# A change to a kernel

A Trainium2 kernel in raw Bass. Each change is traced through the code before it is run; then its result is given, and at the end why.

## The inputs

From the reference program:

~~~python
D_MODEL = 1024
BATCH = 1
SEQ = 1024
DEPTH = 1
CHUNK = 64
Q_BLOCK = 2 * CHUNK
D_MIX = D_MODEL
ATTN_HEADS = 8
HEAD_DIM = 64
D_ATTN = ATTN_HEADS * HEAD_DIM
D_CONV = D_MIX - D_ATTN
CONV_WIDTH = 3
N_EXPERTS = 32
TOP_K = 4
D_EXPERT = D_MODEL
SWIGLU_LIMIT = 7.0
SWIGLU_ALPHA = 1.702
MOE_BLOCK = 128
N_MOD = 6
EPS = 1e-6
SPLITS = (D_ATTN, 2 * D_ATTN, 3 * D_ATTN, 3 * D_ATTN + ATTN_HEADS,
          3 * D_ATTN + ATTN_HEADS + D_CONV, 3 * D_ATTN + ATTN_HEADS + 2 * D_CONV)
D_IN_PROJ = 3 * D_ATTN + ATTN_HEADS + 3 * D_CONV
kernel_name = "hybrid_fox_shortconv_moe_adaln"
_drawn_inputs = setup_inputs
def setup_inputs(seed: int = 0) -> dict:
    key = jax.random.key(seed)
    ks = jax.random.split(key, 20)
    L, D = DEPTH, D_MODEL
    nrm = jax.random.normal
    return {
        "x": nrm(ks[0], (BATCH, SEQ, D), jnp.float32),
        "c": nrm(ks[1], (BATCH, D), jnp.float32),
        "w_ada": nrm(ks[2], (L, D, N_MOD * D), jnp.float32) * (0.5 * D ** -0.5),
        "b_ada": nrm(ks[3], (L, N_MOD * D), jnp.float32) * 0.01,
        "norm1_w": 1.0 + 0.1 * nrm(ks[4], (L, D), jnp.float32),
        "w_in": nrm(ks[5], (L, D, D_IN_PROJ), jnp.float32) * D ** -0.5,
        "b_forget": 3.0 + 0.5 * nrm(ks[6], (L, ATTN_HEADS), jnp.float32),
        "q_norm_w": 1.0 + 0.1 * nrm(ks[7], (L, HEAD_DIM), jnp.float32),
        "k_norm_w": 1.0 + 0.1 * nrm(ks[8], (L, HEAD_DIM), jnp.float32),
        "conv_w": nrm(ks[9], (L, CONV_WIDTH, D_CONV), jnp.float32) * CONV_WIDTH ** -0.5,
        "attn_out_norm_w": 1.0 + 0.1 * nrm(ks[10], (L, D_ATTN), jnp.float32),
        "conv_out_norm_w": 1.0 + 0.1 * nrm(ks[11], (L, D_CONV), jnp.float32),
        "w_out": nrm(ks[12], (L, D_MIX, D), jnp.float32) * D_MIX ** -0.5,
        "norm2_w": 1.0 + 0.1 * nrm(ks[13], (L, D), jnp.float32),
        "w_router": nrm(ks[14], (L, D, N_EXPERTS), jnp.float32) * D ** -0.5,
        "b_router": nrm(ks[15], (L, N_EXPERTS), jnp.float32) * 0.01,
        "w_gate_up": nrm(ks[16], (L, N_EXPERTS, D, 2 * D_EXPERT), jnp.float32) * D ** -0.5,
        "b_gate_up": nrm(ks[17], (L, N_EXPERTS, 2 * D_EXPERT), jnp.float32) * 0.01,
        "w_down": nrm(ks[18], (L, N_EXPERTS, D_EXPERT, D), jnp.float32) * D_EXPERT ** -0.5,
        "b_down": nrm(ks[19], (L, N_EXPERTS, D), jnp.float32) * 0.01,
    }
def setup_inputs(seed=0):
    import zlib
    import numpy as np
    out = dict(_drawn_inputs(seed))
    spreads = {}
    factors = {'b_ada': 3.027,
     'q_norm_w': 3.563,
     'k_norm_w': 3.945,
     'b_router': 6.101,
     'b_gate_up': 29.273,
     'b_down': 35.677}
    for name, (base, spread) in spreads.items():
        noise = np.random.default_rng([zlib.crc32(name.encode()), seed]).standard_normal(out[name].shape)
        drawn = base * np.exp(spread * noise) if base else spread * noise
        out[name] = __import__('jax').numpy.asarray(drawn.astype(out[name].dtype))
    for name, factor in factors.items():
        out[name] = (out[name] * factor).astype(out[name].dtype)
    return out
~~~

## The kernel

This version passes the check below. Parts that the changes do not touch are left out, as marked.

~~~python
import math
from contextlib import ExitStack
import concourse.bass as bass
from concourse import mybir
ALU = mybir.AluOpType
ACT = mybir.ActivationFunctionType
AX_X = mybir.AxisListType.X
F32 = mybir.dt.float32
F32R = mybir.dt.float32r
BF16 = mybir.dt.bfloat16
I32 = mybir.dt.int32
U32 = mybir.dt.uint32
P = 128
# ... lines 14 to 16 left out
    def __init__(self, eng, sem, start=0):
        self.eng, self.sem, self.start, self.n = eng, sem, start, 0
# ... lines 19 to 25 left out
        def sem(name):
            self.held.append(nc.alloc_semaphore(name=name))
            return self.held[-1]
# ... lines 29 to 35 left out
def shared(nc, ctx, a):
    s = Shared()
    s.T, s.D = a["x"].shape[1], a["x"].shape[2]
    s.NT, s.KT = s.T // P, s.D // P
    s.H, s.HD = a["b_forget"].shape[1], a["q_norm_w"].shape[1]
    s.DA, s.DC = s.H * s.HD, a["conv_w"].shape[2]
# ... lines 42 to 44 left out
    s.HALF = 512
    assert s.T == s.D == 1024 and s.DA == s.DC == 512 and s.HD == 64 and s.E == 32
# ... lines 47 to 53 left out
    s.extq_d = dram("extq_d", [s.H, 4, s.T], F32)
    s.extk_d = dram("extk_d", [s.H, 4, s.T], F32)
    s.acc_d = dram("acc_d", [s.T + P, s.D], F32)
    s.topw_d = dram("topw_d", [s.T * s.TOPK + P, 1], F32)
    s.xn_d = dram("xn_d", [s.T, s.D], F32)
    s.list_d = dram("list_d", [s.E * s.T, 3], I32)
    s.ident = sb("ident", [P, P], F32)
    s.eps = sb("eps", [P, 1], F32)
    s.ones_row = sb("ones_row", [1, P], F32)
    s.csilu = sb("csilu", [P, s.KT], F32)
    s.topw_all = sb("topw_all", [P, s.NT, s.TOPK], F32)
    s.table = sb("table", [1, 2, s.E + 1], I32)
    s.gate2 = sb("gate2", [P, s.D], F32)
    s.mask = sb("mask", [P, P], F32R)
    s.ident_r = sb("ident_r", [P, P], F32R)
    s.psum = ctx.enter_context(nc.psum_tensor("psum", [P, 8, 512], F32))
    return s
def project_block(nc, s, a):
    T, D, NT, KT, CT, H, HALF = s.T, s.D, s.NT, s.KT, s.CT, s.H, s.HALF
    SW = 256
    PIECE = 2
    NP = KT // PIECE
    psum = s.psum
    DA, DC = s.DA, s.DC
    NADA = 2 * D // SW
    f0 = 3 * DA
    g0 = f0 + H
    slabs = []
    for base, kind in ((0, "q"), (DA, "k")):
        slabs += [(kind, base + j * SW, SW, j * SW // P) for j in range(DA // SW)]
    slabs += [("v", 2 * DA + j * SW, SW, j) for j in range(DA // SW)]
    slabs += [("f", f0, P, 0)]
    for j in range(DC // SW):
        for off, kind in ((DC, "gc"), (2 * DC, "u"), (0, "gb")):
            slabs += [(kind, g0 + off + j * SW, SW, j * SW // P)]
    units = []
    for j, (kind, col, w, t0) in enumerate(slabs):
# ... lines 91 to 97 stand in the diff
        mine = units[n][1] in ON_ACT
        return mine, sum((u[1] in ON_ACT) == mine for u in units[:n + 1])
    with ExitStack() as ctx:
        def sb(name, shape, dt, stack=ctx):
            return stack.enter_context(nc.sbuf_tensor(name, shape, dt))
        sem = s.semaphores(nc)
        raw = [s.slab[:, :, i * SW:(i + 1) * SW] for i in range(2)]
        whi = [sb(f"a_whi{i}", [P, KT, SW], F32R) for i in range(2)]
        wlo = [sb(f"a_wlo{i}", [P, KT, SW], F32R) for i in range(2)]
        hhi = sb("a_hhi", [P, KT, T], F32R)
        hlo = sb("a_hlo", [P, KT, T], F32R)
        h32 = [sb(f"a_h32_{i}", [P, HALF], F32) for i in range(2)]
        qraw = [sb(f"a_qraw{i}", [P, HALF], F32) for i in range(2)]
        sq = [sb(f"a_sq{i}", [P, HALF], F32) for i in range(2)]
        rstd = [sb(f"a_rstd{i}", [P, HALF], F32) for i in range(2)]
        stage = [sb(f"a_stage{i}", [P, HALF], F32) for i in range(2)]
        vst = [sb(f"a_vst{i}", [P, SW], F32) for i in range(2)]
        cT, ce = sb("a_cT", [P, KT], F32), sb("a_ce", [P, 2 * KT], F32)
        n1w = sb("a_n1w", [P, KT], F32)
        brow = sb("a_brow", [1, 2 * D], F32)
        mod_row = [sb(f"a_modrow{i}", [1, SW], F32) for i in range(2)]
        shift1, gain1 = sb("a_shift1", [P, KT], F32), sb("a_gain1", [P, KT], F32)
        qkw = sb("a_qkw", [P, 2], F32)
        bf = sb("a_bf", [H, 1], F32)
        cvw = sb("a_cvw", [P, 3, CT], F32)
        cnw = sb("a_cnw", [P, CT], F32)
        ss, rs = sb("a_ss", [P, NT], F32), sb("a_rs", [P, 2 * NT], F32)
        headmean = sb("a_headmean", [P, P], F32)
        chanmean = sb("a_chanmean", [P, P], F32)
        nolist = sb("a_nolist", [P, s.E * T // P, 3], I32)
        with ExitStack() as early:
            xin = sb("a_xin", [P, NT, D], F32, early)
        ucv = [sb(f"a_ucv{i}", [P, T + 2], F32) for i in range(2)]
        fz, fa, fe = (sb(f"a_f{i}", [H, HALF], F32) for i in "zae")
        cum = sb("a_cum", [H, T], F32)
# ... lines 133 to 138 stand in the diff
        csilu_e, csilu_ok = sem("a_csilu_e"), sem("a_csilu_ok")
        ada_mm, modrow_ok, cols_mm, mod_ok = sem("a_ada_mm"), sem("a_modrow_ok"), sem("a_cols_mm"), sem("a_mod_ok")
        squares, xnorm = sem("a_squares"), sem("a_xnorm")
        hT_mm, h32_ok, hhi_ok, hlo_ok = sem("a_hT_mm"), sem("a_h32_ok"), sem("a_hhi_ok"), sem("a_hlo_ok")
        whi_ok, wlo_ok = sem("a_whi_ok"), sem("a_wlo_ok")
        unit_mm, ev_act, ev_dve = sem("a_unit_mm"), sem("a_ev_act"), sem("a_ev_dve")
        sq_ok, ms_mm, rstd_ok, qn_ok = sem("a_sq_ok"), sem("a_ms_mm"), sem("a_rstd_ok"), sem("a_qn_ok")
        q_st = [sem(f"a_q_st{i}") for i in range(2)]
        v_st = [sem(f"a_v_st{i}") for i in range(2)]
        fz_ok, fe_ok, fl_ok, ext_ok, ext_st = sem("a_fz_ok"), sem("a_fe_ok"), sem("a_fl_ok"), sem("a_ext_ok"), sem("a_ext_st")
        ylast, csq_ok, cms_mm = sem("a_ylast"), sem("a_csq_ok"), sem("a_cms_mm")
        xrs_ok = sem("a_xrs_ok")
        dve_own, pool_own = sem("a_dve_own"), sem("a_pool_own")
        nolist_st = sem("a_nolist_st")
        qk_units = [n for n, u in enumerate(units) if u[1] in "qk"]
        v_units = [n for n, u in enumerate(units) if u[1] == "v"]
        NQK, NV = len(qk_units), len(v_units)
        def store_q(eng, k):
            j, kind, _, h, tile = units[qk_units[k]]
            dst = s.qT_d if kind == "q" else s.kT_d
            eng.wait_ge(qn_ok, k + 1)
            eng.dma_start(dst[tile * P:(tile + 1) * P, h * HALF:(h + 1) * HALF], stage[k % 2][:, :]
                          ).then_inc(q_st[k % 2], 16)
        def conv_square(eng, y):
            eng.wait_ge(csq_ok, y + 1)
            nc.tensor.matmul(psum[:, 6 + y % 2, :], chanmean[:, :], sq[y % 2][:, :], start=(y < 2),
                             stop=(y >= 2 * CT - 2), skip_group_check=True).then_inc(cms_mm, 1)
        def mod_columns(eng, r):
            eng.wait_ge(modrow_ok, r + 1)
            for q in range(SW // P):
                mm = nc.tensor.matmul(psum[:, 4, r * (SW // P) + q:r * (SW // P) + q + 1],
                                      mod_row[r % 2][:, q * P:(q + 1) * P], s.ones_row[:, 0:1],
                                      start=True, stop=True)
            mm.then_inc(cols_mm, 1)
        with nc.Block() as block:
            @block.sync
            def _(sp):
                sp.dma_start(cT[:, :], a["c"].rearrange("a (k p) -> p (a k)", p=P)).then_inc(c_in, 16)
                for r in range(NADA):
                    if r >= 2:
                        sp.wait_ge(ada_mm, r - 1)
                    sp.dma_start(raw[r % 2][:, :, :],
                                 a["w_ada"][0].rearrange("(k p) n -> p k n", p=P)[:, :, r * SW:(r + 1) * SW]
                                 ).then_inc(ada_in[r % 2], 16)
                for j, (_, col, w, _) in enumerate(slabs):
                    if j < 2:
                        sp.wait_ge(ada_mm, NADA - 1 + j)
                    else:
                        sp.wait_ge(wlo_ok, NP * (j - 1))
                    sp.dma_start(raw[j % 2][:, :, 0:w],
                                 a["w_in"][0].rearrange("(k p) n -> p k n", p=P)[:, :, col:col + w]
                                 ).then_inc(slab_in[j % 2], 16)
            @block.gpsimd
            def _(pool):
                own = Chain(pool, pool_own)
                own.link(nc.gpsimd.memset(s.ident[:, :], 0.0))
                own.link(nc.gpsimd.affine_select(out=s.ident[:, :], in_=s.ident[:, :], compare_op=ALU.not_equal,
                                                 fill=1.0, base=0, pattern=[[-1, P]], channel_multiplier=1))
                own.link(nc.gpsimd.memset(headmean[:, :], 0.0))
                for h in range(2):
                    own.link(nc.gpsimd.memset(headmean[64 * h:64 * h + 64, 64 * h:64 * h + 64], 1.0 / s.HD))
                own.link(nc.gpsimd.memset(chanmean[:, :], 1.0 / DC))
                own.link(nc.gpsimd.memset(nolist[:, :, :], 0))
                for c, base in ((1, T), (2, s.TOPK * T)):
                    own.link(nc.gpsimd.iota(nolist[:, :, c:c + 1].rearrange("p (a n) c -> p a (n c)", n=P),
                                            pattern=[[0, s.E * T // P // P], [1, P]], base=base,
                                            channel_multiplier=0))
# ... lines 206 to 211 stand in the diff
                        pool.wait_ge(ms_mm, k - 1)
                    pool.wait_ge(ev_act, evacuated(n)[1])
                    nc.gpsimd.tensor_tensor(sq[k % 2][:, :], qraw[k % 2][:, :], qraw[k % 2][:, :],
                                            ALU.mult).then_inc(sq_ok, 1)
                    if k >= 2:
                        store_q(pool, k - 2)
                store_q(pool, NQK - 2)
                store_q(pool, NQK - 1)
                for m, n in enumerate(v_units):
                    j, _, _, i, t0 = units[n]
                    pool.wait_ge(ev_act, evacuated(n)[1])
                    pool.dma_start(s.v_d[i * P:(i + 1) * P, t0 * SW:(t0 + 1) * SW], vst[m % 2][:, :]
                                   ).then_inc(v_st[m % 2], 16)
                pool.wait_ge(hT_mm, 16)
                own.link(nc.gpsimd.memset(pone[:, :], 1.0))
                own.link(nc.gpsimd.memset(mone[:, :], -1.0))
                for i in range(2):
                    own.link(nc.gpsimd.memset(ucv[i][:, 0:2], 0.0))
                pool.sem_inc(consts, 1)
                pool.wait_ge(ext_ok, 2)
                for r, (qs, ks) in enumerate(((chi, pone), (clo, pone), (mone, chi), (mone, clo))):
                    for dst, src in ((s.extq_d, qs), (s.extk_d, ks)):
                        v = src[:, :].bitcast(F32) if src in (chi, clo) else src[:, :]
                        pool.dma_start(dst[:, r, :], v).then_inc(ext_st, 16)
                for k in range(2 * CT):
                    ct, h = k // 2, k % 2
                    pool.wait_ge(ylast, k + 1)
                    if k >= 2:
                        pool.wait_ge(cms_mm, k - 1)
                    nc.gpsimd.tensor_tensor(sq[k % 2][:, :], s.convn[:, ct, h * HALF:(h + 1) * HALF],
                                            s.convn[:, ct, h * HALF:(h + 1) * HALF], ALU.mult).then_inc(csq_ok, 1)
                pool.wait_ge(ext_st, 16 * 8)
                pool.wait_ge(nolist_st, 16)
                for i in range(2):
                    pool.wait_ge(q_st[i], 16 * NQK // 2)
                    pool.wait_ge(v_st[i], 16 * NV // 2)
            @block.scalar
            def _(act):
                for i in range(2):
# ... lines 251 to 265 stand in the diff
                    act.wait_ge(x_in[i // 4], 16)
                    if i >= 1:
                        act.wait_ge(squares, i)
                    nc.scalar.activation(s.convn[:, 0, :], xin[:, i, :], ACT.Square,
                                         accum_out=ss[:, i:i + 1]).then_inc(squares, 1)
                    if i % 4 == 3:
                        act.wait_ge(squares, i + 1)
                        act.wait_ge(consts, 1)
                        nc.scalar.activation(rs[:, i - 3:i + 1], ss[:, i - 3:i + 1], ACT.Sqrt, bias=s.eps[:, :],
                                             scale=1.0 / D).then_inc(xrs_ok, 1)
                def split_hi(j):
                    w = slabs[j][2]
                    act.wait_ge(slab_in[j % 2], 16 * (j // 2 + 1))
                    if j >= 2:
                        act.wait_ge(unit_mm, last_unit[j - 2] + 1)
                    for q in range(NP):
                        nc.scalar.activation(whi[j % 2][:, PIECE * q:PIECE * (q + 1), 0:w],
                                             raw[j % 2][:, PIECE * q:PIECE * (q + 1), 0:w],
                                             ACT.Copy).then_inc(whi_ok, 1)
                for u in range(2):
                    for kt in range(KT):
                        n = KT * u + kt
                        act.wait_ge(h32_ok, n + 1)
                        nc.scalar.activation(hhi[:, kt, u * HALF:(u + 1) * HALF], h32[n % 2][:, :],
                                             ACT.Copy).then_inc(hhi_ok, 1)
                    split_hi(u)
                def root(k, bank):
                    if k >= 2:
                        act.wait_ge(qn_ok, k - 1)
                    nc.scalar.activation(rstd[k % 2][:, :], psum[:, bank + k % 2, :], ACT.Sqrt,
                                         bias=s.eps[:, :]).then_inc(rstd_ok, 1)
                k = m = 0
                for n, (j, kind, ct, h, tile) in enumerate(units):
                    if n and units[n - 1][0] != j and 1 <= j < len(slabs) - 1:
                        split_hi(j + 1)
                    act.wait_ge(unit_mm, n + 1) if kind in ON_ACT or kind == "f" else None
                    src = psum[:, n % 4, :]
                    if kind in "qk":
                        if k >= 2:
                            act.wait_ge(qn_ok, k - 1)
                        nc.scalar.activation(qraw[k % 2][:, :], src, ACT.Copy).then_inc(ev_act, 1)
                        k += 1
                    elif kind == "v":
                        if m >= 2:
                            act.wait_ge(v_st[m % 2], 16 * (m // 2))
                        nc.scalar.activation(vst[m % 2][:, :], src[:, 0:SW], ACT.Copy).then_inc(ev_act, 1)
                        m += 1
                    elif kind == "gc":
                        act.wait_ge(squares, NT)
                        nc.scalar.activation(s.convn[:, tile, h * HALF:(h + 1) * HALF], src,
                                             ACT.Copy).then_inc(ev_act, 1)
                    elif kind == "f":
                        act.wait_ge(fz_ok, 3 * h + 3)
                        nc.scalar.activation(fe[:, :], fa[:, :], ACT.Exp, scale=-1.0).then_inc(fe_ok, 1)
                        act.wait_ge(fe_ok, 2 * h + 1)
                        nc.scalar.activation(fa[:, :], fe[:, :], ACT.Ln, bias=1.0).then_inc(fe_ok, 1)
                    if n and units[n - 1][1] in "qk":
                        act.wait_ge(ms_mm, n)
                        root(n - 1, 4)
                for h in range(2):
                    act.wait_ge(cms_mm, 2 * CT - 1 + h)
                    root(NQK + h, 6)
            @block.vector
            def _(dve):
                own = Chain(dve, dve_own)
                dve.wait_ge(csilu_e, 1)
                own.link(nc.vector.tensor_scalar(ce[:, KT:2 * KT], ce[:, 0:KT], 1.0, None, ALU.add))
                own.link(nc.vector.reciprocal(ce[:, 0:KT], ce[:, KT:2 * KT]))
                nc.vector.tensor_tensor(s.csilu[:, :], cT[:, :], ce[:, 0:KT], ALU.mult).then_inc(csilu_ok, 1)
                def xn(i):
                    if i % 4 == 0:
                        dve.wait_ge(xrs_ok, i // 4 + 1)
                        own.link(nc.vector.reciprocal(rs[:, NT + i:NT + i + 4], rs[:, i:i + 4]))
                    nc.vector.tensor_scalar(xin[:, i, :], xin[:, i, :], rs[:, NT + i:NT + i + 1], None,
# ... lines 340 to 346 stand in the diff
                        dve.wait_ge(cols_mm, r - 1)
# ... lines 348 to 353 stand in the diff
                dve.wait_ge(mod_ok, 2)
                def split_lo(j):
                    w = slabs[j][2]
                    for q in range(NP):
                        dve.wait_ge(whi_ok, NP * j + q + 1)
                        part = slice(PIECE * q, PIECE * (q + 1))
                        nc.vector.tensor_tensor(wlo[j % 2][:, part, 0:w], raw[j % 2][:, part, 0:w],
                                                whi[j % 2][:, part, 0:w].bitcast(F32), ALU.subtract).then_inc(wlo_ok, 1)
                def h_lo(n):
                    u, kt = n // KT, n % KT
                    dve.wait_ge(hhi_ok, n + 1)
                    nc.vector.tensor_tensor(hlo[:, kt, u * HALF:(u + 1) * HALF], h32[n % 2][:, :],
                                            hhi[:, kt, u * HALF:(u + 1) * HALF].bitcast(F32),
                                            ALU.subtract).then_inc(hlo_ok, 1)
                for u in range(2):
                    for kt in range(KT):
                        n = KT * u + kt
                        dve.wait_ge(hT_mm, n + 1)
                        if n >= 2:
                            dve.wait_ge(hlo_ok, n - 1)
                        nc.vector.tensor_scalar(h32[n % 2][:, :], psum[:, 5 + n % 3, :], gain1[:, kt:kt + 1],
                                                shift1[:, kt:kt + 1], ALU.mult, ALU.add).then_inc(h32_ok, 1)
                        if kt:
                            h_lo(n - 1)
                    h_lo(KT * u + KT - 1)
                    split_lo(u)
                def norm_qk(k):
                    kind = units[qk_units[k]][1]
                    dve.wait_ge(rstd_ok, k + 1)
                    own.link(nc.vector.reciprocal(rstd[k % 2][:, :], rstd[k % 2][:, :]))
                    if k >= 2:
                        dve.wait_ge(q_st[k % 2], 16 * (k // 2))
                    w = 0 if kind == "q" else 1
                    nc.vector.scalar_tensor_tensor(stage[k % 2][:, :], qraw[k % 2][:, :], qkw[:, w:w + 1],
                                                   rstd[k % 2][:, :], ALU.mult, ALU.mult).then_inc(qn_ok, 1)
                k = y = 0
                for n, (j, kind, ct, h, tile) in enumerate(units):
                    if n and units[n - 1][0] != j and 1 <= j < len(slabs) - 1:
                        split_lo(j + 1)
                    if kind in "qk" or (kind == "v" and k < NQK):
                        if n >= 1 and k < NQK:
                            norm_qk(k)
                            k += 1
                    src = psum[:, n % 4, :]
                    part = slice(h * HALF, (h + 1) * HALF)
                    if kind == "f":
# ... lines 400 to 402 left out
                        nc.vector.tensor_scalar(fz[:, :], src[0:H, :], bf[:, 0:1], None, ALU.add).then_inc(fz_ok, 1)
# ... lines 404 to 411 left out
                        first = 0.0 if h == 0 else cum[:, HALF - 1:HALF]
# ... lines 413 to 421 left out
                    elif kind == "u":
                        dve.wait_ge(unit_mm, n + 1)
                        own.link(nc.vector.tensor_tensor(ucv[tile % 2][:, 2 + h * HALF:2 + (h + 1) * HALF], src,
                                                         s.convn[:, tile, part], ALU.mult))
                        dve.sem_inc(ev_dve, 1)
                        if h:
                            uc = ucv[tile % 2]
                            own.link(nc.vector.tensor_scalar(s.convn[:, tile, :], uc[:, 0:T], cvw[:, 0, tile:tile + 1],
                                                             None, ALU.mult))
                            for tap in (1, 2):
                                own.link(nc.vector.scalar_tensor_tensor(s.convn[:, tile, :], uc[:, tap:tap + T],
                                                                        cvw[:, tap, tile:tile + 1], s.convn[:, tile, :],
                                                                        ALU.mult, ALU.add))
                    elif kind == "gb":
                        dve.wait_ge(unit_mm, n + 1)
                        own.link(nc.vector.tensor_tensor(s.convn[:, tile, part], src, s.convn[:, tile, part], ALU.mult))
                        dve.sem_inc(ev_dve, 1)
                        dve.sem_inc(ylast, 1)
                dve.wait_ge(csq_ok, 2 * CT)
                for h in range(2):
                    dve.wait_ge(rstd_ok, NQK + 1 + h)
                    own.link(nc.vector.reciprocal(rstd[h][:, :], rstd[h][:, :]))
                    for ct in range(CT):
                        part = slice(h * HALF, (h + 1) * HALF)
                        own.link(nc.vector.scalar_tensor_tensor(s.convn[:, ct, part], s.convn[:, ct, part],
                                                                cnw[:, ct:ct + 1], rstd[h][:, :], ALU.mult, ALU.mult))
            @block.tensor
            def _(pe):
                pe.wait_ge(csilu_ok, 1)
                pe.wait_ge(consts, 1)
                for r in range(NADA):
                    pe.wait_ge(ada_in[r % 2], 16 * (r // 2 + 1))
                    if r >= 4:
                        pe.wait_ge(modrow_ok, r - 3)
                    for k in range(KT):
                        mm = nc.tensor.matmul(psum[0:1, r % 4, 0:SW], s.csilu[:, k:k + 1], raw[r % 2][:, k, :],
                                              start=(k == 0), stop=(k == KT - 1))
                    mm.then_inc(ada_mm, 1)
# ... lines 460 to 478 stand in the diff
                        mine, count = evacuated(n - 4)
                        pe.wait_ge(ev_act if mine else ev_dve, count)
                    steps = [(x_, w_, kt) for kt in range(KT) for x_, w_ in ((hhi, whi), (hhi, wlo), (hlo, whi))]
                    for q, (hx, wx, kt) in enumerate(steps):
                        st, sp_ = q == 0, q == len(steps) - 1
                        if kind == "v":
                            mm = nc.tensor.matmul(psum[:, n % 4, 0:SW], hx[:, kt, h * P:(h + 1) * P],
                                                  wx[j % 2][:, kt, :], start=st, stop=sp_)
                        else:
# ... lines 488 to 494 stand in the diff
                        nc.tensor.matmul(psum[:, 4 + k % 2, :], headmean[:, :], sq[k % 2][:, :],
                                         start=True, stop=True).then_inc(ms_mm, 1)
                        k += 1
                    if kind == "gb":
                        y = 2 * tile + h - 1
                        if y >= 0:
                            conv_square(pe, y)
                conv_square(pe, 2 * CT - 1)
def attention_block(nc, s, a):
    T, D, NT, KT, H, HD = s.T, s.D, s.NT, s.KT, s.H, s.HD
    psum = s.psum
    SL = 512
    STEPS = 2 * NT
    chunks = []
    for n in range(STEPS):
        for k0 in range(0, n % NT + 1, 4):
            chunks.append((n, k0, min(4, n % NT + 1 - k0)))
    NCH = len(chunks)
    of = lambda n: [m for m in range(NCH) if chunks[m][0] == n]
    through = lambda n: of(n)[-1] + 1
    R = 4
    assert NCH % R == 0 and NT == KT
    with ExitStack() as ctx:
        def sb(name, shape, dt):
            return ctx.enter_context(nc.sbuf_tensor(name, shape, dt))
        sem = s.semaphores(nc)
        raw = [sb(f"b_raw{i}", [P, KT, SL], F32) for i in range(2)]
        brow = sb("b_brow", [1, 4 * D], F32)
        qf = [sb(f"b_qf{i}", [P, T], F32) for i in range(2)]
        kf = [sb(f"b_kf{i}", [P, T], F32) for i in range(2)]
        q1 = [sb(f"b_q1_{i}", [P, T], F32R) for i in range(2)]
        k1 = [sb(f"b_k1_{i}", [P, T], F32R) for i in range(2)]
        q2 = [sb(f"b_q2_{i}", [P, T], F32R) for i in range(2)]
        k2 = [sb(f"b_k2_{i}", [P, T], F32R) for i in range(2)]
# ... lines 529 to 539 left out
        v_in, brow_in, slab_in = sem("b_v_in"), sem("b_brow_in"), sem("b_slab_in")
# ... lines 541 to 549 left out
        with nc.Block() as block:
            @block.sync
            def _(sp):
                sp.dma_start(brow[:, :], a["b_ada"][0:1, 2 * D:6 * D]).then_inc(brow_in, 16)
                sp.wait_ge(mask_r, 4)
                def load(p, later):
                    for i in range(2):
# ... lines 557 to 569 left out
                        for dst, src in ((q2, s.extq_d), (k2, s.extk_d)):
                            sp.dma_start(dst[i][HD:HD + 4, :].bitcast(F32),
                                         src[bass.ds(2 * p + i, 1), :, :].rearrange("a r t -> (a r) t")
# ... lines 573 to 575 left out
                        sp.dma_start(raw[i][:, :, :], a["w_ada"][0].rearrange("(k p) n -> p k n", p=P)
                                     [:, :, bass.ds(2 * D + (2 * p + i) * SL, SL)]).then_inc(ada_in[i], 16)
                load(0, False)
                with sp.Fori(1, H // 2) as p:
                    load(p, True)
                sp.dma_start(s.slab[:, :, :], a["w_out"][0].rearrange("(k p) n -> p k n", p=P)[:, :, 0:s.HALF]
# ... lines 582 to 590 left out
            def _(act):
# ... lines 592 to 597 left out
                with act.Fori(0, H // 2) as p:
# ... lines 599 to 611 left out
                    for n in range(STEPS):
                        if n == 1:
                            prep(1, p)
                        if n == NT + 2:
                            act.wait_ge(s_mm, STEPS * p + NT)
                            s.settle(act)
                            with act.If(p < H // 2 - 1):
# ... lines 619 to 631 left out
            def _(dve):
# ... lines 633 to 637 left out
                nc.vector.tensor_copy(s.ident_r[:, :], s.ident[:, :]).then_inc(mask_r, 1)
                dve.wait_ge(brow_in, 16)
# ... lines 640 to 648 left out
                with dve.Fori(0, H // 2) as p:
# ... lines 650 to 657 left out
                    def modulation(i):
                        dve.wait_ge(ada_mm, 2 * p + i + 1)
                        at = bass.ds((2 * p + i) * SL, SL)
                        nc.vector.tensor_tensor(s.modrow[:, at], psum[0:1, 7, :], brow[:, at],
# ... lines 662 to 680 left out
                    for n in range(STEPS):
                        if n == 2:
                            prep(1, p)
                        if n == NT + 3:
                            s.settle(dve)
                            with dve.If(p < H // 2 - 1):
# ... lines 687 to 700 left out
            def _(pe):
                pe.wait_ge(mask_r, 6)
                with pe.Fori(0, H // 2) as p:
                    def modulation(n):
# ... lines 705 to 708 left out
                        mm = nc.tensor.matmul(psum[0:1, 7, :], s.csilu[:, k:k + 1], raw[i][:, k, :],
                                              start=(k == 0), stop=(k == KT - 1))
                        if k == KT - 1:
                            mm.then_inc(ada_mm, 1)
                    def scores(n):
# ... lines 714 to 720 left out
                        for c0 in range(0, L, 512):
# ... lines 722 to 726 left out
                            mm = nc.tensor.matmul(to, q2[g][:, rows], k2[g][:, c0:c0 + w], start=False, stop=not diag)
                            if diag:
                                mm = nc.tensor.matmul(to[:, w - P:w], s.ident_r[:, :], s.mask[:, :],
                                                      start=False, stop=True)
                        mm.then_inc(s_mm, 1)
                    def turn(n):
                        pe.wait_ge(exp_ok, STEPS * p + n + 1)
                        for m in of(n):
# ... lines 735 to 737 left out
                            for t in range(cnt):
                                mm = nc.tensor.transpose(psum[:, 4 + m % 2, t * P:(t + 1) * P],
                                                         pr[n % 2][:, (k0 + t) * P:(k0 + t + 1) * P], s.ident[:, :])
                            mm.then_inc(pt_mm, 1)
                    def values(n):
# ... lines 743 to 747 left out
                        for m in of(n):
                            _, k0, cnt = chunks[m]
                            pe.wait_ge(ptlo_ok, NCH * p + m + 1)
                            for t in range(cnt):
                                kt = k0 + t
                                cols = slice(t * P, (t + 1) * P)
                                nc.tensor.matmul(psum[:, 6, 0:2 * HD], pthi[m % R][:, cols], vhl[:, kt, g, :],
                                                 start=(kt == 0), stop=False)
                                mm = nc.tensor.matmul(psum[:, 6, 0:HD], ptlo[m % R][:, cols],
                                                      vhl[:, kt, g, 0:HD], start=False, stop=(kt == i))
                            mm.then_inc(pv_mm, 1)
# ... lines 759 to 768 left out
def mixer_block(nc, s, a):
    T, D, NT, KT, CT, E, K4 = s.T, s.D, s.NT, s.KT, s.CT, s.E, s.TOPK
    psum = s.psum
    SL = 512
    NS = D // SL
    PIECE = 2
    NP = KT // PIECE
    with ExitStack() as ctx:
        def sb(name, shape, dt):
            return ctx.enter_context(nc.sbuf_tensor(name, shape, dt))
        sem = s.semaphores(nc)
# ... lines 780 to 782 left out
        gate1 = sb("c_gate1", [P, D], F32)
        awbc = sb("c_awbc", [P, s.DA], F32)
        n2bc = sb("c_n2bc", [P, D], F32)
        gain2, shift2 = sb("c_gain2", [P, D], F32), sb("c_shift2", [P, D], F32)
        wr = sb("c_wr", [P, KT, E], F32)
        brbc = sb("c_brbc", [P, E], F32)
        xt = [sb(f"c_xt{i}", [P, D], F32) for i in range(2)]
# ... lines 790 to 794 left out
        xn2 = [sb(f"c_xn2_{i}", [P, D], F32) for i in range(2)]
        h2T = [sb(f"c_h2T{i}", [P, KT, P], F32) for i in range(2)]
        dump, adump = sb("c_dump", [P, D], F32), sb("c_adump", [P, s.DA], F32)
# ... lines 798 to 811 left out
        w_in, small_in, slab_in = sem("c_w_in"), sem("c_small_in"), sem("c_slab_in")
# ... lines 813 to 839 left out
        with nc.Block() as block:
            @block.sync
            def _(sp):
                for dst, src in ((n2bc[:, :], a["norm2_w"].broadcast_to([P, D])),
# ... lines 844 to 846 left out
                    sp.dma_start(dst, src).then_inc(small_in, 16)
# ... lines 848 to 900 left out
            def _(act):
# ... lines 902 to 908 left out
                for g, dst in enumerate((gate1, s.gate2, shift2)):
                    act.wait_ge(bc_mm, g + 1)
                    nc.scalar.activation(dst[:, :], psum[:, 2 * g:2 * g + 2, :].rearrange("p b n -> p (b n)"),
# ... lines 912 to 931 left out
                def x1_square(i, b):
# ... lines 933 to 938 left out
                    nc.scalar.activation(st[b][:, 4:5], st[b][:, 3:4], ACT.Sqrt, bias=s.eps[:, :],
                                         scale=1.0 / D).then_inc(xrs_ok, 1)
# ... lines 941 to 957 left out
            def _(dve):
                for j in range(NS):
# ... lines 960 to 964 left out
                    if j == 0:
                        dve.wait_ge(small_in, 16 * 4)
# ... lines 967 to 1083 left out
            def _(pe):
                for g, at in enumerate((0, 3 * D, D, 2 * D)):
                    for h in range(2):
                        mm = nc.tensor.matmul(psum[:, 2 * g + h, :], s.ones_row[:, :],
                                              s.modrow[:, at + h * 512:at + (h + 1) * 512], start=True, stop=True)
                    mm.then_inc(bc_mm, 1)
# ... lines 1090 to 1092 left out
                def turn_attention(i, b):
# ... lines 1094 to 1096 left out
                    for t in range(CT):
                        mm = nc.tensor.transpose(psum[:, 4, t * P:(t + 1) * P], an[b][:, t * P:(t + 1) * P], s.ident[:, :])
                    mm.then_inc(at_mm, 1)
                def project(i, b):
# ... lines 1101 to 1103 left out
                    for j in range(NS):
                        for kt in range(KT):
                            k = kt % CT
                            hi = athi[b][:, k * P:(k + 1) * P] if kt < CT else cthi[b][:, k, :]
                            lo = atlo[b][:, k * P:(k + 1) * P] if kt < CT else ctlo[b][:, k, :]
                            for q, (m_, w_) in enumerate(((hi, whi), (hi, wlo), (lo, whi))):
                                mm = nc.tensor.matmul(psum[:, 2 * b + j, :], m_, w_[j][:, kt, :],
                                                      start=(kt == 0 and q == 0), stop=(kt == KT - 1 and q == 2))
                    mm.then_inc(y_mm, 1)
                def turn_norm(i, b):
# ... lines 1114 to 1116 left out
                    for k in range(KT):
                        mm = nc.tensor.transpose(psum[:, 5 + k // 4, (k % 4) * P:(k % 4 + 1) * P],
                                                 xn2[b][:, k * P:(k + 1) * P], s.ident[:, :])
                    mm.then_inc(h2_mm, 1)
                def logits(i, b):
# ... lines 1122 to 1124 left out
                    for k in range(KT):
                        mm = nc.tensor.matmul(psum[:, 7, 0:E], h2T[b][:, k, :], wr[:, k, :],
                                              start=(k == 0), stop=(k == KT - 1))
                    mm.then_inc(lg_mm, 1)
# ... lines 1129 to 1145 left out
                pe.wait_ge(small_in, 16 * 4)
# ... lines 1147 to 1150 left out
def expert_block(nc, s, a, out):
    T, D, KT, E = s.T, s.D, s.KT, s.E
    psum = s.psum
    F = a["w_down"].shape[2]
    SL, GB = 512, s.GB
    GU, DN = 2 * F // SL, D // SL
    NRAW, NW = 6, 4
    KH = KT // 2
# ... lines 1159 to 1163 left out
    assert GU == 4 and DN == 2 and NH % NRAW == 0 and NH % NW == 0 and F == D
    with ExitStack() as ctx:
        def sb(name, shape, dt):
            return ctx.enter_context(nc.sbuf_tensor(name, shape, dt))
        sem = s.semaphores(nc)
        ring = sb("d_raw", [P, (NRAW - 2) * KH, SL], F32)
        raw = [s.slab[:, 0:KH, :], s.slab[:, KH:KT, :]] + [ring[:, i * KH:(i + 1) * KH, :] for i in range(NRAW - 2)]
        braw = ring[:, 2 * KH:, :].rearrange("p k n -> p (k n)")[:, 0:2 * F + D]
        whi = [sb(f"d_whi{i}", [P, KH, SL], F32R) for i in range(NW)]
        wlo = [sb(f"d_wlo{i}", [P, KH, SL], F32R) for i in range(NW)]
        xg = [sb(f"d_xg{b}", [P, D], F32) for b in range(2)]
# ... lines 1175 to 1188 left out
        yst = [sb(f"d_yst{b}", [P, D], F32) for b in range(2)]
        bhl = sb("d_bhl", [P, 2 * F + D], F32R)
# ... lines 1191 to 1243 left out
        with nc.Block() as block:
            @block.sync
            def _(sp):
# ... lines 1247 to 1250 left out
                def load(e, g, n):
                    j, h = HALVES[n]
                    vacated(g, n)
                    if j < GU:
                        at = (j % 2) * F + (j // 2) * SL
                        src = gu[bass.ds(e, 1), h, :, :, at:at + SL]
                    else:
                        at = (j - GU) * SL
                        src = dn[bass.ds(e, 1), h, :, :, at:at + SL]
                    sp.dma_start(raw[n % NRAW], src.rearrange("e p k n -> (e p) k n")).then_inc(raw_in[n % NRAW], 16)
# ... lines 1261 to 1516 left out
            def _(pe):
# ... lines 1518 to 1520 left out
                def xt(b, count):
                    pe.wait_ge(xg_in[b], 16 * count)
                    for k in range(KT):
                        mm = nc.tensor.transpose(psum[:, 6 + k // KH, (k % KH) * P:(k % KH + 1) * P],
                                                 xg[b][:, k * P:(k + 1) * P], s.ident[:, :])
                        if k % KH == KH - 1:
                            mm.then_inc(xt_mm[b], 1)
                def turn(g, i, b, sh):
                    pe.wait_ge(act_ok, pair_count(g, i, b, sh))
                    for t in range(4):
                        mm = nc.tensor.transpose(psum[:, 6 + b, t * P:(t + 1) * P], act_t[b][:, t * P:(t + 1) * P],
                                                 s.ident[:, :])
                    mm.then_inc(at_mm, sh)
# ... lines 1534 to 1544 left out
                def half(g, n, b, sh, blocks):
# ... lines 1546 to 1553 left out
                    if h == 1:
# ... lines 1555 to 1557 left out
                        mm = nc.tensor.matmul(to, pick[:, :], bhl[:, at:at + SL], start=False, stop=False)
                        if j == GU + DN - 1 and b == blocks - 1:
                            mm.then_inc(pick_free, 1)
                    hi, lo = (xthi, xtlo) if j < GU else (athi, atlo)
                    for k in range(KH):
                        if b == 0 and k % 2 == 0:
                            pe.wait_ge(wlo_ok, RAW_CRED + 2 * NH * g + 2 * n + k // 2 + 1)
                        for q, (m_, w_) in enumerate(((hi, whi), (hi, wlo), (lo, whi))):
                            mm = nc.tensor.matmul(to, m_[b][:, KH * h + k, :], w_[n % NW][:, k, :],
                                                  start=(h == 0 and k == 0 and q == 0),
                                                  stop=(h == 1 and k == KH - 1 and q == 2))
                        if b == blocks - 1 and k % 2 == 1 and counted(n, k // 2):
                            mm.then_inc(w_free, 1)
                    if h == 1:
                        mm.then_inc(gu_mm if j < GU else dn_mm, sh)
# ... lines 1573 to 1597 left out
def build(nc, arrays, out):
    with ExitStack() as ctx:
        ctx.enter_context(nc.allow_non_contiguous_dma(reason="vectors of up to 4 KB, turned to columns"))
        s = shared(nc, ctx, arrays)
        s.slab = s.sb("slab", [P, s.KT, s.HALF], F32)
        with ExitStack() as mixer:
# ... lines 1604 to 1607 left out
            s.modrow = s.sb("modrow", [1, 4 * s.D], F32, mixer)
# ... lines 1609 to 1613 left out
_INS = ['x', 'c', 'w_ada', 'b_ada', 'norm1_w', 'w_in', 'b_forget', 'q_norm_w', 'k_norm_w', 'conv_w',
        'attn_out_norm_w', 'conv_out_norm_w', 'w_out', 'norm2_w', 'w_router', 'b_router',
        'w_gate_up', 'b_gate_up', 'w_down', 'b_down']
_OUTS = [((1, 1024, 1024), 'float32')]
def kernel(**inputs):
# ... lines 1619 to 1624 left out
    for name in _INS:
        v = _np.ascontiguousarray(inputs[name])
        arrays[f"in_{name}_dram"] = v
        args[name] = nc.dram_tensor(f"in_{name}_dram", v.shape, _mybir.dt.from_np(v.dtype), kind="ExternalInput").ap()
    (shape, dtype), = _OUTS
    out = nc.dram_tensor("out_0_dram", shape, _mybir.dt.from_np(_np.dtype(dtype)), kind="ExternalOutput").ap()
# ... lines 1631 to 1633 left out
~~~

## The check

Each version is built for the chip and then run in the instruction-level simulator with its race detector on. The run must end, and the outputs must be finite and agree with the reference within bounds. A version can fail by a data race, a semaphore race, a deadlock, NaN or inf, wrong values, a read of memory that it has not written, or a refusal by the build. The simulator fills memory that was never written with NaN and refuses most reads of bytes that still belong to an earlier tile. The race detector takes semaphore waits and drains, with what follows from them, as order. Queue order serves between TensorE's matmuls and transposes, except in the row-tile case below; on another engine it does not order a compute instruction's write after an earlier compute instruction's read, whatever the distance. It also counts as data races, when nothing orders them, two engines on one PSUM bank and 32-partition quadrant, reads included; two matmuls from different row tiles of one tiling mode into one bank and quadrant; and two Pool instructions in which different Q7 cores both read or both write the same 16 partitions, the cores being counted from each operand's start partition. A wait on an engine's compute instruction covers its earlier compute instructions. Most reads of SBUF or PSUM bytes last written under another tensor's name are refused, padding included.

## Change 1, to the kernel above

~~~diff
--- before.py
+++ after.py
@@ -91,7 +91,10 @@
         if kind == "v":
             units += [(j, kind, 0, i, t0) for i in range(NT)]
         else:
-            units += [(j, kind, ct, h, t0 + ct) for ct in range(w // P) for h in range(T // HALF)]
+            pieces = [(ct, h) for ct in range(w // P) for h in range(T // HALF)]
+            if j == 0:
+                pieces.sort(key=lambda piece: piece[1])
+            units += [(j, kind, ct, h, t0 + ct) for ct, h in pieces]
     last_unit = {j: n for n, (j, *_) in enumerate(units)}
     ON_ACT = ("q", "k", "v", "gc")
     def evacuated(n):
@@ -133,6 +136,7 @@
         chi, clo = sb("a_chi", [H, T], F32R), sb("a_clo", [H, T], F32R)
         pone, mone = sb("a_pone", [H, T], F32), sb("a_mone", [H, T], F32)
         c_in, x_in, small_in = sem("a_c_in"), [sem(f"a_x_in{i}") for i in range(2)], sem("a_small_in")
+        brow_in = sem("a_brow_in")
         ada_in = [sem(f"a_ada_in{i}") for i in range(2)]
         slab_in = [sem(f"a_slab_in{i}") for i in range(2)]
         consts = sem("a_consts")
@@ -206,6 +210,15 @@
                 own.link(nc.gpsimd.memset(s.ones_row[:, :], 1.0))
                 own.link(nc.gpsimd.memset(s.eps[:, :], EPS))
                 pool.sem_inc(consts, 1)
+                col = lambda v, n: v.rearrange("a (k p) -> p (a k)", p=n)
+                loads = [(n1w[:, :], col(a["norm1_w"], P)), (bf[:, :], col(a["b_forget"], H)),
+                         (cnw[:, :], col(a["conv_out_norm_w"], P))]
+                loads += [(cvw[:, j, :], col(a["conv_w"][0, j:j + 1, :], P)) for j in range(3)]
+                for h in range(2):
+                    loads += [(qkw[64 * h:64 * h + 64, 0:1], col(a["q_norm_w"], 64)),
+                              (qkw[64 * h:64 * h + 64, 1:2], col(a["k_norm_w"], 64))]
+                for dst, src in loads:
+                    pool.dma_start(dst, src).then_inc(small_in, 16)
                 pool.dma_start(s.list_d.rearrange("(p n) a -> p n a", p=P), nolist[:, :, :]).then_inc(nolist_st, 16)
                 for k, n in enumerate(qk_units):
                     if k >= 2:
@@ -251,15 +264,7 @@
                     act.dma_start(xin[:, 4 * i:4 * i + 4, :],
                                   a["x"][0, 512 * i:512 * i + 512, :].rearrange("(t p) d -> p t d", p=P)
                                   ).then_inc(x_in[i], 16)
-                col = lambda v, n: v.rearrange("a (k p) -> p (a k)", p=n)
-                loads = [(n1w[:, :], col(a["norm1_w"], P)), (bf[:, :], col(a["b_forget"], H)),
-                         (cnw[:, :], col(a["conv_out_norm_w"], P)), (brow[:, :], a["b_ada"][0:1, 0:2 * D])]
-                loads += [(cvw[:, j, :], col(a["conv_w"][0, j:j + 1, :], P)) for j in range(3)]
-                for h in range(2):
-                    loads += [(qkw[64 * h:64 * h + 64, 0:1], col(a["q_norm_w"], 64)),
-                              (qkw[64 * h:64 * h + 64, 1:2], col(a["k_norm_w"], 64))]
-                for dst, src in loads:
-                    act.dma_start(dst, src).then_inc(small_in, 16)
+                act.dma_start(brow[:, :], a["b_ada"][0:1, 0:2 * D]).then_inc(brow_in, 16)
                 act.wait_ge(c_in, 16)
                 nc.scalar.activation(ce[:, 0:KT], cT[:, :], ACT.Exp, scale=-1.0).then_inc(csilu_e, 1)
                 for i in range(NT):
@@ -340,7 +345,7 @@
                                             ALU.mult).then_inc(xnorm, 1)
                 for i in range(NT):
                     xn(i)
-                dve.wait_ge(small_in, 16 * 11)
+                dve.wait_ge(brow_in, 16)
                 for r in range(NADA):
                     dve.wait_ge(ada_mm, r + 1)
                     if r >= 2:
@@ -348,6 +353,7 @@
                     nc.vector.tensor_tensor(mod_row[r % 2][:, :], psum[0:1, r % 4, 0:SW],
                                             brow[:, r * SW:(r + 1) * SW], ALU.add).then_inc(modrow_ok, 1)
                 dve.wait_ge(cols_mm, NADA)
+                dve.wait_ge(small_in, 16 * 10)
                 nc.vector.tensor_copy(shift1[:, :], psum[:, 4, 0:KT]).then_inc(mod_ok, 1)
                 nc.vector.scalar_tensor_tensor(gain1[:, :], psum[:, 4, KT:2 * KT], 1.0, n1w[:, :],
                                                ALU.add, ALU.mult).then_inc(mod_ok, 1)
@@ -460,19 +466,25 @@
                     if r:
                         mod_columns(pe, r - 1)
                 mod_columns(pe, NADA - 1)
-                for u in range(2):
-                    pe.wait_ge(xnorm, 4 * (u + 1))
-                    for kt in range(KT):
-                        n = KT * u + kt
-                        if n >= 3:
-                            pe.wait_ge(h32_ok, n - 2)
-                        for t in range(4):
-                            mm = nc.tensor.transpose(psum[:, 5 + n % 3, t * P:(t + 1) * P],
-                                                     xin[:, 4 * u + t, kt * P:(kt + 1) * P], s.ident[:, :])
-                        mm.then_inc(hT_mm, 1)
-                pe.wait_ge(hlo_ok, 2 * KT)
+                def turn_x(n):
+                    u, kt = n // KT, n % KT
+                    if n >= 3:
+                        pe.wait_ge(h32_ok, n - 2)
+                    for t in range(4):
+                        mm = nc.tensor.transpose(psum[:, 5 + n % 3, t * P:(t + 1) * P],
+                                                 xin[:, 4 * u + t, kt * P:(kt + 1) * P], s.ident[:, :])
+                    mm.then_inc(hT_mm, 1)
+                pe.wait_ge(xnorm, 4)
+                for n in range(KT):
+                    turn_x(n)
+                pe.wait_ge(xnorm, 8)
                 k = 0
+                second = {0: range(KT, KT + 3), 1: range(KT + 3, KT + 6), 2: range(KT + 6, 2 * KT)}
                 for n, (j, kind, ct, h, tile) in enumerate(units):
+                    for x_piece in second.get(n, ()):
+                        turn_x(x_piece)
+                    if n in (0, 2):
+                        pe.wait_ge(hlo_ok, KT * (n // 2 + 1))
                     if n == 0 or units[n - 1][0] != j:
                         pe.wait_ge(wlo_ok, NP * (j + 1))
                     if n >= 4:
@@ -488,7 +500,7 @@
                             mm = nc.tensor.matmul(psum[:, n % 4, :], wx[j % 2][:, kt, ct * P:(ct + 1) * P],
                                                   hx[:, kt, h * HALF:(h + 1) * HALF], start=st, stop=sp_)
                     mm.then_inc(unit_mm, 1)
-                    if n and units[n - 1][1] in "qk":
+                    while n >= 2 and k < min(n, NQK):
                         pe.wait_ge(sq_ok, k + 1)
                         if k >= 2:
                             pe.wait_ge(rstd_ok, k - 1)
~~~

### Trace

1. The hunks, in order.
- Slab 0's four (ct, h) pieces are sorted by h; `units` order changes for n = 0..3.
- New semaphore `brow_in`.
- Pool gains ten loads (`n1w`, `bf`, `cnw`, three `cvw`, four `qkw`) on `small_in`, before the `nolist` store.
- ACT loses those loads and keeps `brow`, now on `brow_in`.
- DVE waits `brow_in` at 16 before the modulation rows.
- DVE waits `small_in` at 160 before `shift1` and `gain1`.
- PE: `turn_x` replaces the transpose loop. The second half of x is turned before units 0, 1 and 2; the `hlo_ok` wait splits into 8 and 16.
- PE: the headmean matmul on banks 4 and 5 sits in a `while` that starts at n = 2.

2. Unit order. The sort is stable, so slab 0 gives n=0 (ct0,h0), n=1 (ct1,h0), n=2 (ct0,h1), n=3 (ct1,h1). `last_unit[0]` stays 3. `evacuated` counts kinds only, all "q" here. Is any consumer tied to the old order? `store_q` takes `h` and `tile` from `units[qk_units[k]]`, and `norm_qk` takes only the kind. The order of addresses follows the list, so each stage lands in its own slice of `qT_d`.

3. Counts of the moved loads. The list has 1+1+1 entries, then 3, then 2·2: ten, so 160 is exactly their total. Only Pool's DMAs raise `small_in` and only ACT's raises `brow_in`. A full total over several DMAs cannot be met early, since every one must contribute its 16; the Trainium skill's DMA page warns only about partial counts shared by transfers in flight. Neither wait is such a partial count.

4. First readers of the moved bytes. `brow` is read in `mod_row`, after `brow_in` ≥ 16. `n1w` is read in `gain1`, after 160. `qkw`, `cvw` and `cnw` are read by DVE later in its queue, also behind that wait, as is `bf[:, 0:1]` in the "f" unit. No printed ACT, Pool or PE line reads any of them. Could Pool be blocked ahead of the loads? Before them stand only its own chain and `sem_inc(consts, 1)`, neither needing another engine. The name `col` is defined locally in Pool before use.

5. Are Pool's loads legal? They are plain fp32 copies from DRAM to SBUF, with no cast or transpose. The element-wise patterns make about 1024 + 8 + 512 + 1536 + 256 = 3336 element pairs. At 16 bytes a descriptor that is about 53 KB per side, against a carveout of 16 KiB on each of 16 partitions, 256 KiB. The overflow named in the skill's hang page is not near. Destinations are declared before `xin` opens, so they do not lie in the bytes that `ucv` and the later buffers reuse.

6. The transposes, first trips. `turn_x(0..7)` wait `xnorm` 4 and, from n=3, `h32_ok` n−2. Then comes `xnorm` 8, which DVE reaches before it touches modulation. Before unit 0: `turn_x(8)` uses bank 5+8%3 = 7, last read by DVE at n=5, and waits `h32_ok` 6. `turn_x(9)` uses bank 5 and waits 7; `turn_x(10)` uses bank 6 and waits 8. All three thresholds are reached from `hT_mm` ≤ 8, with ACT producing `hhi_ok` in step.

7. Does unit 0 read finished operands? It waits `hlo_ok` 8 and `wlo_ok` 4. `hlo_ok` 8 means `h_lo(0..7)`, each behind `hhi_ok` n+1, so columns 0:512 of both are complete. Units 0 and 1 both have h=0 and read just those columns. Writes to columns 512:1024 running alongside touch other bytes. `wlo_ok` 4 comes from `split_lo(0)`, which follows `h_lo(7)` and needs ACT's `split_hi(0)`; that follows only u=0's `hhi` work and slab 0's load.

8. Can DVE and PE lock on the second half? DVE at n=8 waits `hT_mm` 9, supplied before unit 0. It can run to n=10. Before unit 1, `turn_x(11)` waits `h32_ok` 9, `turn_x(12)` 10 and `turn_x(13)` 11: all fed by transposes 8..10. Before unit 2, `turn_x(14)` waits 12 and `turn_x(15)` waits 13. Both come from transposes already issued. Then `hlo_ok` 16 needs DVE's `h_lo(15)` and ACT's u=1 copies, which stand before ACT's unit loop. The ring is open.

9. The `while` counts. n=0 and 1 issue none. At n=2 k goes 0, 1, with min(2,16)=2. At n=3 k=2; a middle trip n=9 issues k=8; n=16 issues k=15; n=17 finds 16 < 16 false. Sixteen increments of `ms_mm`, as NQK = 16, so `sq_ok` and the later `rstd_ok` numbers keep their totals.

10. Does delaying k=0 stall ACT? ACT at n=0 evacuates unit 0, then at n=1 evacuates unit 1 and waits `ms_mm` 1. PE reaches that matmul after unit 2, whose start needs no evacuation because n < 4. `sq_ok` 1 and 2 need `ev_act` 1 and 2, both given before ACT's stop. Pool's k=0 and 1 have no `ms_mm` wait. So `ms_mm` reaches 2, and root(0) runs. Then k=2 at n=3 needs `sq_ok` 3: `ev_act` 3 behind `qn_ok` 1, behind `rstd_ok` 1. DVE gives `norm_qk(0)` at its n=1, after `split_lo(1)`, fed by ACT's `split_hi(1)`. No circular wait appears.

11. Bank reuse between headmean and turns. k=0 writes bank 4, k=1 bank 5. Bank 5 also carried x pieces 0, 3, 6, 9, 12 and 15. Would k=1 meet DVE's read of piece 15? Both matmuls come after PE's `hlo_ok` 16 wait at n=2, and `h_lo(15)` follows that read in DVE completion order. Bank 4's modulation read is covered too. At k=2, bank 4 waits `rstd_ok` 1, root(0)'s read. Had the matmul stayed at n=1, bank 4 alone would have been involved, so nothing is left exposed.

12. Aliased bytes. `xin` is still read up to `turn_x(15)`, now amid units. Pool's `pone`, `mone` and `ucv` memsets wait `hT_mm` 16. DVE and ACT write `fz`, `fa` and `cum` only in "f", after units behind those turns; `ucv` follows in "u". The delay therefore does not expose `xin`.

13. Weighing. No fault was found. The riskiest new access is unit 0 reading half of `hhi`/`hlo` while the other half is produced; the h-sort and `hlo_ok` 8 close it, with `hlo_ok` 16 closing unit 2 and bank 5. The residual doubt is in unprinted lines that might depend on the moved loads. The forecast is a pass.

Verdict before the run: it passes the check (chance of passing: 92 in 100).

### Result

The version passed the check. It also gave the right result on a Trainium2 chip.

## Why change 1 passed

A near version deadlocked:

~~~text
DeadlockException: Deadlock detected!
simulate(): machine quiescent with 51 timeline(s) still parked — deadlock:
  core 0 I-1298: parked on SemWait { wait: SyncWait { sync_type: semaphore, id: 128, ant_name: Some("a_sq_ok"), wait_mode: sem_ge_imm, wait_value: Some(1), wait_reg: None }, receive_overhead_ns: 29 }
  core 0 I-1317: parked on DeviceA
~~~

From that version to this one:

~~~diff
--- before.py
+++ after.py
@@ -501,5 +501,5 @@
                                                   hx[:, kt, h * HALF:(h + 1) * HALF], start=st, stop=sp_)
                     mm.then_inc(unit_mm, 1)
-                    if n and units[n - 1][1] in "qk":
+                    while n >= 2 and k < min(n, NQK):
                         pe.wait_ge(sq_ok, k + 1)
                         if k >= 2:
~~~

The place most likely to break is the first headmean matmul, now that x pieces 14 and 15 are turned only before unit 2: `second = {... 2: range(KT + 6, 2 * KT)}`.

ACT reaches its unit loop, and so the first `ev_act`, only after all sixteen `hhi` copies. Those need `h32_ok` 16, which needs `hT_mm` 16, so both transposes must be issued first.

The near version kept `if n and units[n - 1][1] in "qk"`. At n=1 PE therefore met `pe.wait_ge(sq_ok, k + 1)` with k=0. Pool's square needs `ev_act` 1, ACT stops for `h32_ok` 15, DVE for `hT_mm` 15, and PE would issue that transpose only before n=2. The message shows the wait on `a_sq_ok` at value 1; the rest of the ring is read from the code, as the text is cut.

`while n >= 2 and k < min(n, NQK)` puts the first `sq_ok` wait after pieces 14 and 15. It then catches up with k=0 and 1 at n=2; the `ev_act` 1 and 2 that these need are given before ACT's first `ms_mm` wait. The order by h lets units 0 and 1 run on `hlo_ok` 8.

The rule comes from the code: an in-order queue must not wait on work that depends on its own later instructions.

The trace in hindsight. The forecast was right. Steps 8, 9 and 10 decide it together: the transposes can all be issued, n=0 and n=1 issue no headmean matmul, and the catch-up at n=2 feeds ACT. The weak point is the emphasis: step 8 left the `sq_ok` wait out of the ring, step 11 weighed a matmul at n=1 only for its banks, and step 13 named the half-finished `hhi`/`hlo` read as the main risk. None says that the old condition would deadlock. The run settles, for the simulator, step 13's doubt about unprinted users of the moved loads; the chip run also gave the right result.

To carry over. When producer work is moved between the trips of a consumer loop on one in-order queue, check every wait in the earlier trips, side matmuls included, for a chain through other engines back to the work now issued later.
